# A change to a kernel

A Trainium2 kernel in raw Bass. Each change is traced through the code before it is run; then its result is given, and at the end why.

## The inputs

From the reference program:

~~~python
D_MODEL = 1024
BATCH = 1
SEQ = 1024
DEPTH = 2
DEC_BATCH = 8
DEC_SEQ = 8
PAST_LEN = 1024
PAGE_SIZE = 128
N_A_LAYERS = DEPTH // 2
N_B_LAYERS = DEPTH - N_A_LAYERS
D_CONV = D_MODEL
CONV_W = 3
N_HEADS = 16
HEAD_DIM = 64
D_ATT = N_HEADS * HEAD_DIM
D_PLE = 256
Q_BLOCK = 128
EPS = 1e-6
NEG_INF = -1e30
kernel_name = "yoco_shortconv_forgetting_attention_step"
_drawn_inputs = setup_inputs
def setup_inputs(seed: int = 0) -> dict:
    key = jax.random.key(seed)
    ks = jax.random.split(key, 24)
    f32 = jnp.float32
    n_pages = PAST_LEN // PAGE_SIZE
    n_pool = (5 * DEC_BATCH * n_pages) // 4
    nrm = lambda k, shape, s: jax.random.normal(k, shape, f32) * s
    x_prompt = nrm(ks[0], (BATCH, SEQ, D_MODEL), 1.0)
    x_sample = nrm(ks[1], (DEC_BATCH, DEC_SEQ, D_MODEL), 1.0)
    p_prompt = nrm(ks[2], (DEPTH, BATCH, SEQ, D_PLE), 1.0)
    p_sample = nrm(ks[3], (DEPTH, DEC_BATCH, DEC_SEQ, D_PLE), 1.0)
    state_conv = nrm(ks[4], (N_A_LAYERS, DEC_BATCH, CONV_W - 1, D_CONV), 1.0)
    cache_k = nrm(ks[5], (n_pool, PAGE_SIZE, N_HEADS, HEAD_DIM), 1.0)
    cache_v = nrm(ks[6], (n_pool, PAGE_SIZE, N_HEADS, HEAD_DIM), 1.0)
    head_bias = 2.0 + 4.0 * jax.random.uniform(ks[7], (N_HEADS,), f32)
    cache_logf = jax.nn.log_sigmoid(head_bias + nrm(ks[8], (n_pool, PAGE_SIZE, N_HEADS), 1.0))
    page_table = jax.random.permutation(ks[9], n_pool)[:DEC_BATCH * n_pages].reshape(
        DEC_BATCH, n_pages).astype(jnp.int32)
    norm_a = 1.0 + nrm(ks[10], (N_A_LAYERS, D_MODEL), 0.02)
    w_in_a = nrm(ks[11], (N_A_LAYERS, D_MODEL, 4 * D_CONV), D_MODEL ** -0.5)
    conv_w_a = nrm(ks[12], (N_A_LAYERS, CONV_W, D_CONV), CONV_W ** -0.5)
    w_out_a = nrm(ks[13], (N_A_LAYERS, D_CONV, D_MODEL), 0.5 * D_CONV ** -0.5)
    norm_kv = 1.0 + nrm(ks[14], (D_MODEL,), 0.02)
    w_kv = nrm(ks[15], (D_MODEL, 2 * D_ATT + N_HEADS), D_MODEL ** -0.5)
    b_f = 2.0 + 4.0 * jax.random.uniform(ks[16], (N_HEADS,), f32)
    norm_b = 1.0 + nrm(ks[17], (N_B_LAYERS, D_MODEL), 0.02)
    w_in_b = nrm(ks[18], (N_B_LAYERS, D_MODEL, 2 * D_ATT), D_MODEL ** -0.5)
    w_out_b = nrm(ks[19], (N_B_LAYERS, D_ATT, D_MODEL), 0.5 * D_ATT ** -0.5)
    w_ple_proj = nrm(ks[20], (DEPTH, D_PLE, D_MODEL), 0.5 * D_PLE ** -0.5)
    w_ple_gate = nrm(ks[21], (DEPTH, D_MODEL, D_MODEL), D_MODEL ** -0.5)
    norm_f = 1.0 + nrm(ks[22], (D_MODEL,), 0.02)
    return {
        "x_prompt": x_prompt, "x_sample": x_sample, "p_prompt": p_prompt, "p_sample": p_sample,
        "state_conv": state_conv, "cache_k": cache_k, "cache_v": cache_v, "cache_logf": cache_logf,
        "page_table": page_table,
        "norm_a": norm_a, "w_in_a": w_in_a, "conv_w_a": conv_w_a, "w_out_a": w_out_a,
        "norm_kv": norm_kv, "w_kv": w_kv, "b_f": b_f,
        "norm_b": norm_b, "w_in_b": w_in_b, "w_out_b": w_out_b,
        "w_ple_proj": w_ple_proj, "w_ple_gate": w_ple_gate, "norm_f": norm_f,
    }
def setup_inputs(seed=0):
    import zlib
    import numpy as np
    out = dict(_drawn_inputs(seed))
    spreads = {}
    factors = {'norm_kv': 2.871, 'norm_b': 8.0, 'norm_f': 2.824}
    for name, (base, spread) in spreads.items():
        noise = np.random.default_rng([zlib.crc32(name.encode()), seed]).standard_normal(out[name].shape)
        drawn = base * np.exp(spread * noise) if base else spread * noise
        out[name] = __import__('jax').numpy.asarray(drawn.astype(out[name].dtype))
    for name, factor in factors.items():
        out[name] = (out[name] * factor).astype(out[name].dtype)
    return out
~~~

## The kernel

This version passes the check below. Parts that the changes do not touch are left out, as marked.

~~~python
from contextlib import ExitStack
import numpy as np
import concourse.bass as bass
from concourse import mybir
F32 = mybir.dt.float32
F32R = mybir.dt.float32r
BF16 = mybir.dt.bfloat16
I32 = mybir.dt.int32
ALU = mybir.AluOpType
ACT = mybir.ActivationFunctionType
AXX = mybir.AxisListType.X
P = 128
D = 1024
KC = D // P
SEQ, DB, DS = 1024, 8, 8
NS = DB * DS
TT = SEQ + NS
PLE, PC = 256, 2
H, HD = 16, 64
NPAIR = H // 2
# ... lines 21 to 24 left out
SCALE = HD ** -0.5
# ... lines 26 to 30 left out
G_A, G_KV, G_B, G_F, G_CW, G_ST, G_N = 0, 1, 2, 3, 4, 7, 24
N_A1, N_A2, N_A3, N_F, N_B1, N_B2, N_B3, N_END = 0, 32, 40, 48, 49, 81, 89, 97
# ... lines 33 to 35 left out
B_B2 = B_B1 + 96
# ... lines 37 to 47 left out
PIECES = 48
assert sum(x[1] for x in STEPS if x[0] == "D") == PIECES
P_OFF = [sum((x + 1) * P for x in range(qb)) for qb in range(2 * QG + 1)]
# ... lines 51 to 57 stand in the diff
}
START = {name: n for per in LEAD.values() for name, n in per.items()}
def f(x):
    return x.bitcast(F32)
def program(nc, a, o, d):
    es = ExitStack()
    with es:
        def sb(ctx, name, shape, dt=F32):
            return ctx.enter_context(nc.sbuf_tensor(name, shape, dt))
        def sem(name):
            return es.enter_context(nc.semaphore(name))
        raw = sb(es, "w_raw", [P, 2, KC + PC, P])
        whi = sb(es, "w_hi", [P, 2, KC + PC, P], F32R)
        wlo = sb(es, "w_lo", [P, 2, KC + PC, P], F32R)
        ident = sb(es, "ident", [P, P])
        ones = sb(es, "ones", [P, P])
        tri = sb(es, "tri", [P, P])
        identb = sb(es, "identb", [P, P], BF16)
        maskb = sb(es, "maskb", [P, P], BF16)
        same = sb(es, "same", [NS, NS])
        maskQ = sb(es, "maskQ", [NS, NS], BF16)
# ... lines 79 to 84 stand in the diff
        sl.close()
        qd = sb(es, "qd", [P, NPAIR, DB, 2 * DS])
        knT = sb(es, "knT", [P, NPAIR, NS])
        zsS = sb(es, "zsS", [P, NPAIR, NS])
        vnew = sb(es, "vnew", [NS, D])
        lfn = sb(es, "lfn", [P, 9, H])
        cn = sb(es, "cn", [NS, H])
        sh = ExitStack()
# ... lines 93 to 119 stand in the diff
        QA = sb(s1, "QA", [P, 2, SEQ], F32R)
        QB = sb(s1, "QB", [HD + AUG, 2, SEQ], F32R)
        VS = sb(s1, "VS", [P, PAGES, 2, P], F32R)
# ... lines 123 to 127 left out
        zf = sb(s1, "zf", [P, TT])
        yT = sb(s1, "yT", [P, TT])
# ... lines 130 to 157 left out
        Osb = sb(s2, "Osb", [P, 2, P])
        s2.close()
# ... lines 160 to 176 stand in the diff
        sems = {k: sem(k) for k in names}
        def loaded(n0, per=2, i=0):
            return 32 * (n0 // 2 + 1) + 16 * per * i
        block = es.enter_context(nc.Block())
# ... lines 181 to 183 left out
        w_kv, w_in_b, w_out_b = wv(a["w_kv"]), wv(a["w_in_b"][0]), wv(a["w_out_b"][0])
# ... lines 185 to 194 left out
        o_yp = o["y_prompt"][0].rearrange("(t p) c -> p t c", p=P)
        o_ys = o["y_sample"].rearrange("b t c -> (b t) c")
# ... lines 197 to 203 left out
        def at_pair(t, j):
            return t[:, bass.ds(j, 1)]
        @block.sync
        def _(sp):
# ... lines 208 to 210 left out
            for src, r, n in ((a["norm_a"][0:1, :], G_A, 1), (row(a["norm_kv"]), G_KV, 1),
# ... lines 212 to 214 left out
                sp.dma_start(sZ[r:r + n, 0:D], src).then_inc(sems["in_rows"], 16)
            sp.dma_start(Y[:, 4:8, 0:D], x_p[:, 4:8, :]).then_inc(sems["in_x1"], 16)
            sp.dma_start(sA[0:NS, 0:D], x_s).then_inc(sems["in_x2"], 16)
# ... lines 218 to 224 left out
            def load(n, par, src, proj=None, cols=P):
                sp.wait_ge(sems["w_split"], START["w_split"] + n - 1)
                sp.sem_inc(sems["sp_step"], 1)
                if proj is None:
                    for c in (0, 4):
                        sp.dma_start(raw[:, par, c:c + 4, 0:cols], src[:, c:c + 4, :]).then_inc(sems[f"w_in{par}"], 16)
# ... lines 231 to 238 stand in the diff
                for dst, src in ((sA[:, 0:D], p_p[r][:, 0:4, :]), (sZ[:, 0:D], p_p[r][:, 4:8, :])):
                    sp.dma_start(dst.rearrange("p (t c) -> p t c", c=PLE), src).then_inc(sems[f"ple{r}_in"], 16)
                sp.dma_start(sU[0:NS, 0:PLE], p_s[r]).then_inc(sems[f"ple{r}_in"], 16)
# ... lines 242 to 245 left out
            with sp.Fori(0, KC) as j:
                for t in range(4):
                    load(4 * j + t, t % 2, w_in_a[:, :, bass.ds(A1_COLS[t] + P * j, P)])
                    with nc.allow_non_contiguous_dma(reason="16 log forget values per row"):
                        for pg in (2 * t, 2 * t + 1):
                            sp.dma_start(at_pair(LFP[:, pg], j).rearrange("p b h -> p (b h)"), cl[page(j, pg), :]).then_inc(sems["s_logf"], 16)
            load_out(N_A2, w_out_a)
# ... lines 253 to 260 stand in the diff
            for k in range(KC):
                sp.dma_start(d["x"][k], X[:, k, :]).then_inc(sems["x_parked"], 16)
            load(N_B1, N_B1 % 2, w_kv[:, :, 0:P])
# ... lines 264 to 279 left out
                sp.wait_ge(sems["kv_nat"], 6 * j + 3 * t + 3)
                sp.sem_inc(sems["sp_step"], 1)
                o_p, o_s = o_kv[t]
                sp.dma_start(o_p[:, :, bass.ds(P * j, P)], KN[:, 0:8, :]).then_inc(sems["kv_out"], 16)
                sp.dma_start(o_s[:, bass.ds(P * j, P)], KN[0:NS, 8, :]).then_inc(sems["kv_out"], 16)
# ... lines 285 to 295 left out
            def half1(j, more):
# ... lines 297 to 301 left out
                sp.wait_ge(sems["o_done"], START["o_done"] + 4 * j + 4)
                sp.sem_inc(sems["sp_step"], 1)
                sp.dma_start(d["y"][bass.ds(j, 1)].rearrange("a p n -> (a p) n"), yT[:, 0:SEQ]).then_inc(sems["y_out"], 16)
# ... lines 305 to 317 left out
            half1(NPAIR - 1, False)
            sp.wait_ge(sems["y_out"], START["y_out"] + 16 * NPAIR)
            sp.wait_ge(sems["kv_out"], START["kv_out"] + 64 * NPAIR)
# ... lines 321 to 326 stand in the diff
                    if pg == 0:
                        sp.wait_ge(sems["s_pv"], START["s_pv"] + b)
# ... lines 329 to 335 left out
                    sp.sem_inc(sems["sp_step"], 1)
                    sp.dma_start(Kr[:, pg, :], ck[rows, :]).then_inc(sems[f"k_in{pg}"], 16)
# ... lines 338 to 355 stand in the diff
        def _(g):
            g.memset(ones[:, :], 1.0)
            g.memset(ident[:, :], 0.0)
# ... lines 359 to 382 left out
            g.drain().then_inc(sems["const_ready"], 1)
            def gain(par, r, count, done=None):
# ... lines 385 to 412 left out
            for t in range(1, 4):
                gain_b1(0, t)
# ... lines 415 to 420 stand in the diff
                pe.sem_inc(sems[k], n)
            mm, tp = pe.matmul, pe.transpose
            def tile(n, par, bank, free, hr=None, k0=0, nk=KC, hi=Hhi, lo=Hlo):
                pe.wait_ge(sems["w_split"], START["w_split"] + n + 1)
# ... lines 425 to 435 left out
            pe.wait_ge(sems["const_ready"], 1)
# ... lines 437 to 440 left out
            for k in range(KC):
                for h_ in range(2):
                    if k == 0:
                        pe.wait_ge(sems[f"in_x{h_}"], 16)
                    else:
                        pe.wait_ge(sems[("x_act", "x_dve")[h_]], (k, 2 * k - 1)[h_])
                    for i in range(4):
                        last = tp(PS[:, h_, i * P:(i + 1) * P], Y[:, 4 * h_ + i, k * P:(k + 1) * P], ident[:, :])
                    last.then_inc(sems["x_turned"], 1)
# ... lines 450 to 456 stand in the diff
            with pe.Fori(0, KC) as j:
                for t in range(4):
                    free = [lambda b: pe.wait_ge(sems["dve_evac"], START["dve_evac"] + 6 * j - 3 + b + 1), lambda b: pe.wait_ge(sems["act_evac"], 6 * j + b + 1),
                            lambda b: pe.wait_ge(sems["dve_evac"], START["dve_evac"] + 6 * j + b + 1), lambda b: pe.wait_ge(sems["act_evac"], 6 * j + 3 + b + 1)][t]
                    tile(4 * j + t, t % 2, 0, free, hr=0)
            def out_tiles(n0, ed0, hr):
                with pe.Fori(0, KC // 2) as i:
                    for u in range(2):
                        tile(n0 + 2 * i + u, (n0 + u) % 2, 0,
                             lambda b: pe.wait_ge(sems["dve_evac"], START["dve_evac"] + ed0 + 6 * i + 3 * u - 3 + b + 1), hr=hr)
            def feed(r, n0, ea0, ed0, hr):
# ... lines 468 to 479 left out
                pe.wait_ge(sems["dve_evac"], START["dve_evac"] + ed0)
                with pe.Fori(0, KC // 2) as i:
                    for u in range(2):
                        n, par = n0 + 2 * i + u, (n0 + u) % 2
                        tile(n, par, 0, lambda b: pe.wait_ge(sems["act_evac"], ea0 + 6 * i + 3 * u - 3 + b + 1), hr=hr)
                        tile(n, par, 3, lambda b: pe.wait_ge(sems["dve_evac"], START["dve_evac"] + ed0 + 6 * i + 3 * u - 3 + b + 1),
                             k0=KC, nk=PC, hi=PTh, lo=PTl)
# ... lines 487 to 509 left out
            def dense_piece(j, half, p):
                i, b, k = 2 * half + p // 24, p % 24 // KC, p % KC
                g_ = 4 * j + 3 + i
                par = (N_B1 + 3 + i) % 2
                if p % 24 == 0:
                    pe.wait_ge(sems["w_split"], START["w_split"] + N_B1 + g_ + 1)
# ... lines 516 to 527 left out
                    pe.wait_ge(sems["staged"], 3 * j + (1, 3)[t])
                if i == 2:
                    pe.wait_ge(sems["kv_nat"], 6 * j + 3 * t + 1)
# ... lines 531 to 534 left out
                last.then_inc(sems["kv_turned"], 1)
# ... lines 536 to 540 left out
                    pe.wait_ge(sems["kq_lo"], 3 * j + 2 + hh)
# ... lines 542 to 555 left out
                    pe.wait_ge(sems["kv_nat"], 6 * j + 6 + 3 * hh)
                pe.wait_ge(sems["p_lo"], START["p_lo"] + 24 * j + u - 1)
# ... lines 558 to 566 left out
                    pe.wait_ge(sems["o_done"], START["o_done"] + 4 * j + 2 * hh + grp)
                    pe.wait_ge(sems["v_lo"], j + 1)
                pe.wait_ge(sems["p_lo"], START["p_lo"] + 24 * j + u + 1)
# ... lines 570 to 603 left out
            pe.wait_ge(sems["p_lo"], START["p_lo"] + 24 * NPAIR)
            pe.wait_ge(sems["o_done"], START["o_done"] + 4 * NPAIR)
# ... lines 606 to 630 left out
                pe.wait_ge(sems["s_osb"], START["s_osb"] + b)
# ... lines 632 to 654 left out
                    pe.wait_ge(sems["s_pt1"], START["s_pt1"] + 2 * b + 1 + s_)
# ... lines 656 to 665 left out
                pe.wait_ge(sems["s_osb"], START["s_osb"] + b + 1)
# ... lines 667 to 673 left out
                pe.wait_ge(sems["s_pt1"], START["s_pt1"] + 2 * b)
# ... lines 675 to 696 left out
            with pe.Fori(0, DB - 1) as b:
                sample_batch(b, True)
# ... lines 699 to 715 stand in the diff
            for k, n in LEAD["scalar"].items():
                act.sem_inc(sems[k], n)
            af = act.activation
            def w_hi(par, blocks, count=None, gained=None, nk=KC):
                if gained is None:
                    act.wait_ge(sems[f"w_in{par}"], count)
                else:
# ... lines 723 to 738 stand in the diff
                    af(rs[:, s:e], PS[:, 3 + b, 0:e - s], ACT.Sqrt, scale=1.0 / D, bias=small[:, 31:32]).then_inc(sems[f"n{r}_rt"], 1)
# ... lines 740 to 753 stand in the diff
                for t in range(4):
                    act.drain()
# ... lines 756 to 759 left out
                    if t in (0, 2):
                        act.wait_ge(sems["dve_evac"], START["dve_evac"] + 6 * j)
                        for b, (s, e) in enumerate(BLK):
                            act.wait_ge(sems["block_done"], START["block_done"] + 12 * j + 3 * t + b + 1)
                            if t == 0:
                                af(sA[:, s:e], PS[:, b, 0:e - s], ACT.Copy).then_inc(sems["act_evac"], 1)
                            else:
                                af(sZ[:, s:e], PS[:, b, 0:e - s], ACT.Silu).then_inc(sems["act_evac"], 1)
            peeled(act, KC, conv_layer)
            act.wait_ge(sems["dve_evac"], START["dve_evac"] + ED_A2)
            act.wait_ge(sems["block_done"], START["block_done"] + B_A2)
            split_hi(Y)
            def out_tiles(n0, b0):
                def body(i, last):
                    for u in range(2):
                        n = n0 + u + 1
                        if last and u == 1:
                            w_hi(n % 2, b0 + 21, loaded(n, 2, 3), nk=KC + PC)
                        else:
                            w_hi(n % 2, b0 + 6 * i + 3 * u, loaded(n, 2, i))
                peeled(act, KC // 2, body)
            def feed(r, n0, b0, ed0, next_hi):
                for g_ in range(6):
# ... lines 783 to 785 left out
                    af(PTh[:, c, h_ * 512:h_ * 512 + n], PS[:, 3 + h_, 0:n], ACT.Copy).then_inc(sems[f"ple{r}_hi"], 1)
                act.wait_ge(sems["dve_evac"], START["dve_evac"] + ed0)
                act.wait_ge(sems["block_done"], START["block_done"] + b0)
                split_hi(X)
                def body(i, last):
                    for u in range(2):
# ... lines 792 to 794 left out
                        else:
                            w_hi((n0 + u + 1) % 2, b0 + 12 * i + 6 * u, loaded(n0 + u + 1, 2, i), nk=KC + PC)
                        act.wait_ge(sems["x_sum"], START["x_sum"] + 8 * r + 2 * i + u - 1)
# ... lines 798 to 813 stand in the diff
            act.wait_ge(sems["x_parked"], 16 * KC)
            for b, (s, e) in enumerate(BLK):
                act.wait_ge(sems["block_done"], START["block_done"] + B_F + b + 1)
                af(fl[:, s:e], PS[0:H, b, 0:e - s], ACT.Identity, bias=bf_col[:, 0:1]).then_inc(sems["act_evac"], 1)
# ... lines 818 to 821 left out
            af(fm[:, :], fe[:, :], ACT.Ln, bias=1.0).then_inc(sems["f_ln"], 1)
# ... lines 823 to 827 left out
            def exp_scores(j, hh, qb):
                n = (qb + 1) * P
                act.wait_ge(sems["rowmax"], 16 * j + 8 * hh + qb + 1)
                af(Pb[:, P_OFF[qb]:P_OFF[qb + 1]], score_bank(qb)[:, 0:n], ACT.Exp, bias=small[:, qb:qb + 1],
                   accum_out=small[:, 8 + qb:9 + qb]).then_inc(sems["exp"], 1)
            def p_hi(j, hh, grp, kb):
# ... lines 834 to 836 left out
                act.wait_ge(sems["pv"], START["pv"] + 24 * j + u - 1)
                af(pTh[:, kb % 2, q0 * P:512], PS[:, 5 + kb % 2, q0 * P:512], ACT.Copy).then_inc(sems["p_hi"], 1)
# ... lines 839 to 845 stand in the diff
                for half in range(2):
                    af(KA[64 * half:64 * half + 64, hh, :], stK[64 * hh:64 * hh + 64, 0:SEQ], ACT.Copy)
# ... lines 848 to 851 left out
            def evacuate(j, half, i, b, attend):
                g_ = 4 * j + 3 + i
                s, e = BLK[b]
                if i == 0 and b == 0:
                    act.wait_ge(sems["o_done"], START["o_done"] + 4 * j)
                if i == 1 and b == 0 and attend:
                    act.wait_ge(sems["kq_lo"], 3 * j + 3)
                if i == 2 and b == 0 and attend:
                    act.wait_ge(sems["kv_turned"], 6 * j + 6)
                if i == 3 and b == 0:
                    act.wait_ge(sems["kq_lo"], 3 * j + 6)
                act.wait_ge(sems["block_done"], START["block_done"] + B_B1 + 3 * g_ + b + 1)
                af((zf, stK, stQ, stQ)[i][:, s:e], PS[:, b, 0:e - s], ACT.Copy,
                   scale=SCALE if i == 2 else 1.0).then_inc(sems["act_evac"], 1)
                if b < NB - 1:
# ... lines 867 to 874 stand in the diff
                    q_hi(0)
                    act.drain().then_inc(sems["kq_hi"], 1)
            leaves = [{7: (0, 0), 15: (0, 1), 23: (0, 2), 31: (1, 0), 39: (1, 1), 47: (1, 2)},
                      {7: (2, 0), 15: (2, 1), 23: (2, 2), 37: (3, 0), 39: (3, 1), 47: (3, 2)}]
            def beside(j, half, p, attend, more):
# ... lines 880 to 882 left out
                if half == 0 and p == 4 and attend:
                    act.wait_ge(sems["kv_nat"], 6 * j + 6)
                    act.wait_ge(sems["pv"], START["pv"] + 24 * j)
                    af(VS[:, :, :, 0:HD], KN[:, 0:8, :].rearrange("p t (h n) -> p t h n", h=2), ACT.Copy).then_inc(sems["v_hi"], 1)
                if half == 1 and p == 0 and more:
                    k_hi(0)
                    act.drain().then_inc(sems["kq_hi"], 1)
# ... lines 890 to 895 left out
                    act.drain().then_inc(sems["kq_hi"], 1)
# ... lines 897 to 926 left out
            def sample_batch(b, more):
# ... lines 928 to 940 left out
                for r in (0, 2, 4):
                    bank, s_, k0 = P_ROUNDS[r]
                    act.wait_ge(sems["s_back"], 5 * b + r + 1)
                    if k0 == PAGES:
                        af(PsT[0:NS, :, 8, :], PS[0:NS, bank, 0:2 * P].rearrange("p (s n) -> p s n", s=2), ACT.Copy).then_inc(sems["s_pt0"], 1)
                    else:
                        af(PsT[:, s_, k0:k0 + 4, :].rearrange("p t n -> p (t n)"), PS[:, bank, :], ACT.Copy).then_inc(sems["s_pt0"], 1)
                if more:
# ... lines 949 to 974 stand in the diff
                ve.sem_inc(sems[k], n)
            tt_, ts_, stt = ve.tensor_tensor, ve.tensor_scalar, ve.scalar_tensor_tensor
# ... lines 977 to 982 stand in the diff
                ve.wait_ge(sems["x_turned"], 3 * k + 2)
# ... lines 984 to 995 stand in the diff
                ve.drain()
            def h_lo(src, k, h0):
                ve.wait_ge(sems["h_hi"], h0 + k + 1)
                tt_(Hlo[:, k, :], src, f(Hhi[:, k, :]), ALU.subtract).then_inc(sems["h_ready"], 1)
            def normed(r, gain, h0):
                reciprocals(r)
                for k in range(KC + 1):
# ... lines 1003 to 1018 stand in the diff
                    if last and t == 3:
                        w_lo(N_A2 % 2, N_A2)
                    else:
                        w_lo((t + 1) % 2, 4 * j + t + 1)
                    ve.drain()
                    if t == 1:
                        for b, (s, e) in enumerate(BLK):
# ... lines 1026 to 1032 left out
                            ins.then_inc(sems["dve_evac"], 1)
# ... lines 1034 to 1051 left out
                    if t == 3:
                        for b, (s, e) in enumerate(BLK):
                            ve.wait_ge(sems["block_done"], START["block_done"] + 12 * j + 9 + b + 1)
                            tt_(at_pair(Y, j).rearrange("p a n -> p (a n)")[:, s:e], PS[:, b, 0:e - s], sC[:, s:e],
                                ALU.mult).then_inc(sems["dve_evac"], 1)
            peeled(ve, KC, conv_layer)
            def split_lo(src, h0):
                for k in range(KC):
                    h_lo(src[:, k, :], k, h0)
# ... lines 1061 to 1071 stand in the diff
                peeled(ve, KC // 2, body)
            def feed(r, n0, b0, ea0, h0):
                for g_ in range(6):
                    ve.wait_ge(sems[f"ple{r}_hi"], g_ + 1)
                    c, h_ = divmod(g_, 3)
                    n = 512 if h_ < 2 else NS
# ... lines 1078 to 1083 stand in the diff
                        if last and u == 1:
                            if r == 0:
                                w_lo(n % 2, N_F)
                        else:
                            w_lo(n % 2, n + 2 * i, nk=KC + PC)
                        for b, (s, e) in enumerate(BLK):
                            ve.wait_ge(sems["act_evac"], ea0 + 6 * i + 3 * u + b + 1)
                            ve.wait_ge(sems["block_done"], START["block_done"] + b0 + 12 * i + 6 * u + 3 + b + 1)
# ... lines 1092 to 1104 stand in the diff
            ve.memset(one16[:, :], 1.0)
            ve.wait_ge(sems["f_ln"], 1)
            stt(out=lfT[:, :], in0=fl[:, :], scalar=0.0, in1=fm[:, :], op0=ALU.min, op1=ALU.subtract)
# ... lines 1108 to 1118 left out
            ve.tensor_copy(lf8[:, :, :], lfn[0:NS, 8, :].unsqueeze(1).to_broadcast([NS, DB, H])).then_inc(sems["s_lf8"], 1)
# ... lines 1120 to 1135 left out
            def p_lo(j, hh, grp, kb):
# ... lines 1137 to 1140 left out
                    ALU.subtract).then_inc(sems["p_lo"], 1)
# ... lines 1142 to 1146 left out
                tt_(yT[hs, cols], yT[hs, cols], zf[hs, cols], ALU.mult).then_inc(sems["o_done"], 1)
            def keep_part(j, t, i):
                if i == 0:
                    ve.wait_ge(sems["kv_out"], START["kv_out"] + 64 * j + 32 * t)
                    if t == 0:
                        ve.wait_ge(sems["v_hi"], j)
                ve.wait_ge(sems["kv_turned"], 6 * j + 3 * t + i + 1)
                if i < 2:
                    x, n = TURN_PARTS[i][0], len(TURN_PARTS[i])
                    ve.tensor_copy(KN[:, x:x + n, :].rearrange("p t n -> p (t n)"), PS[:, 5 + i, 0:n * P]).then_inc(sems["kv_nat"], 1)
# ... lines 1157 to 1161 left out
                    ve.drain().then_inc(sems["kv_nat"], 1)
# ... lines 1163 to 1174 left out
            def beside(j, half, p, attend, more):
# ... lines 1176 to 1178 left out
                if half == 0 and p == 6 and attend:
                    ve.wait_ge(sems["v_hi"], j + 1)
                    tt_(VS[:, :, :, HD:], KN[:, 0:8, :].rearrange("p t (h n) -> p t h n", h=2),
                        f(VS[:, :, :, 0:HD]), ALU.subtract).then_inc(sems["v_lo"], 1)
                if half == 1 and p == 2 and more:
                    ve.wait_ge(sems["kq_hi"], 3 * j + 4)
                    k_lo(0)
                    ve.tensor_copy(at_pair(knT, j + 1).rearrange("p a n -> p (a n)"), stK[:, SEQ:])
                    ve.drain().then_inc(sems["kq_lo"], 1)
                if half == 1 and p == 27 and more:
                    ve.wait_ge(sems["kq_hi"], 3 * j + 5)
                    q_lo(0)
                    q_sample(j + 1, 0)
                    ve.drain().then_inc(sems["kq_lo"], 1)
                if half == 1 and p == 34 and more:
                    ve.wait_ge(sems["kq_hi"], 3 * j + 6)
                    k_lo(1)
                    q_lo(1)
# ... lines 1197 to 1209 stand in the diff
                for step in STEPS:
                    if step[0] == "S":
# ... lines 1212 to 1241 left out
            ve.wait_ge(sems["y_out"], START["y_out"] + 16 * NPAIR)
            ve.wait_ge(sems["kv_out"], START["kv_out"] + 64 * NPAIR)
# ... lines 1244 to 1247 left out
                               PS[:, 1, :].rearrange("p (i n) -> p i n", i=4)).then_inc(sems["s_kt1"], 1)
# ... lines 1249 to 1263 left out
            def sample_batch(b, more):
# ... lines 1265 to 1283 left out
                    ve.tensor_copy(PsT[:, s_, k0:k0 + 4, :].rearrange("p t n -> p (t n)"), PS[:, bank, :]).then_inc(sems["s_pt1"], 1)
# ... lines 1285 to 1290 left out
                ve.drain().then_inc(sems["s_osb"], 1)
# ... lines 1292 to 1303 left out
            ve.tensor_copy(onesr[:, :], ones[0:NS, 0:1].to_broadcast([NS, 512]))
            ve.drain()
# ... lines 1306 to 1336 stand in the diff
OUTS = [("y_prompt", (1, SEQ, D)), ("y_sample", (DB, DS, D)), ("conv_prompt", (1, 1, CW - 1, D)),
        ("k_prompt", (1, SEQ, H, HD)), ("v_prompt", (1, SEQ, H, HD)), ("logf_prompt", (1, SEQ, H)),
        ("conv_sample", (1, DB, CW - 1, D)), ("k_sample", (DB, DS, H, HD)), ("v_sample", (DB, DS, H, HD)),
# ... lines 1340 to 1359 left out
~~~

## The check

Each version is built for the chip and then run in the instruction-level simulator with its race detector on. The run must end, and the outputs must be finite and agree with the reference within bounds. A version can fail by a data race, a semaphore race, a deadlock, NaN or inf, wrong values, a read of memory that it has not written, or a refusal by the build. The simulator fills memory that was never written with NaN and refuses most reads of bytes that still belong to an earlier tile. The race detector takes semaphore waits and drains, with what follows from them, as order. Queue order serves between TensorE's matmuls and transposes, except in the row-tile case below; on another engine it does not order a compute instruction's write after an earlier compute instruction's read, whatever the distance. It also counts as data races, when nothing orders them, two engines on one PSUM bank and 32-partition quadrant, reads included; two matmuls from different row tiles of one tiling mode into one bank and quadrant; and two Pool instructions in which different Q7 cores both read or both write the same 16 partitions, the cores being counted from each operand's start partition. A wait on an engine's compute instruction covers its earlier compute instructions. Most reads of SBUF or PSUM bytes last written under another tensor's name are refused, padding included.

## Change 1, to the kernel above

~~~diff
--- before.py
+++ after.py
@@ -51,7 +51,7 @@
 P_ROUNDS = [(2, 0, 0), (3, 0, 4), (4, 0, PAGES), (5, 1, 0), (7, 1, 4)]
 LEAD = {
     "tensor": {"block_done": 6, "score": 1, "turned": 1, "pv": 1, "s_score": 2, "s_pv": 1},
-    "vector": {"w_split": 2, "x_sum": 2, "dve_evac": 6, "o_done": 1, "p_lo": 1, "s_kt1": 1, "s_pt1": 1, "s_osb": 1,
+    "vector": {"n0_acc": 2, "n1_acc": 2, "n2_acc": 2, "w_split": 2, "x_sum": 2, "dve_evac": 6, "o_done": 1, "p_lo": 1, "s_kt1": 1, "s_pt1": 1, "s_osb": 1,
                "s_out": 1},
     "scalar": {"exp": 1, "s_kt0": 1, "s_exp": 1, "s_pt0": 1},
     "sync": {"kv_out": 16, "y_out": 16},
@@ -79,6 +79,7 @@
         GT = sb(es, "GT", [P, KC, G_N])
         bf_col = sb(es, "bf_col", [H, 1])
         pt = sb(es, "pt", [1, DB * PAGES], I32)
+        rt = sb(es, "rt", [P, 9])
         small = sb(es, "small", [P, 32])
         sl = ExitStack()
         LFP = sb(sl, "LFP", [P, PAGES, DB, H])
@@ -93,27 +94,25 @@
         Hhi = sb(sh, "Hhi", [P, KC, TT], F32R)
         Hlo = sb(sh, "Hlo", [P, KC, TT], F32R)
         sa = ExitStack()
-        X = sb(sa, "X", [P, KC, TT])
-        Y = sb(sa, "Y", [P, KC, TT])
         sA = sb(sa, "scrA", [P, TT])
         sU = sb(sa, "scrU", [P, 2 + SEQ + DB * (DS + 2)])
         sC = sb(sa, "scrC", [P, TT])
         sZ = sb(sa, "scrZ", [P, TT])
         uc = sb(sa, "uc", [P, KC, 18])
-        sa.close()
-        Up = sU[:, 0:2 + SEQ]
-        Us = sU[:, 2 + SEQ:].rearrange("p (b t) -> p b t", b=DB)
-        ss, sq = sC, [sA, sZ]
-        rs = sC
+        X = sb(sa, "X", [P, KC, TT])
+        sy = ExitStack()
+        Y = sb(sy, "Y", [P, KC, TT])
+        sy.close()
         sp_ = ExitStack()
-        Xp = sb(sp_, "X_again", [P, KC, TT])
         PTh = sb(sp_, "PTh", [P, PC, TT], F32R)
         PTl = sb(sp_, "PTl", [P, PC, TT], F32R)
         sg = sb(sp_, "sg", [P, 2, TT])
         sp_.close()
-        pn = sA
-        pn2 = sZ
-        pnS = sU
+        sa.close()
+        Up = sU[:, 0:2 + SEQ]
+        Us = sU[:, 2 + SEQ:].rearrange("p (b t) -> p b t", b=DB)
+        ss, rs = sC, sC
+        sq = [[sU[:, 0:TT], sZ[:, :]], [sA[:, :], sZ[:, :]], [sA[:, :], sZ[:, :]]]
         s1 = ExitStack()
         KA = sb(s1, "KA", [P, 2, SEQ], F32R)
         KB = sb(s1, "KB", [HD + AUG, 2, SEQ], F32R)
@@ -160,17 +159,20 @@
         PS = es.enter_context(nc.psum_tensor("PS", [P, 8, 512], F32))
         flat = PS[:, :, :].rearrange("p b n -> p (b n)")
         S = flat[:, 3 * 512:6 * 512]
+        uc_rows = Y[0:18, 6, 0:D]
+        def y_rows(tt):
+            return Y[:, tt, 0:D] if tt < 8 else sU[0:NS, 0:D]
         def score_bank(qb):
             return PS[:, 3 + qb % 2, :] if qb < 4 else S
         names = (
             "const_ready sp_step in_rows in_x0 in_x1 in_x2 w_in0 w_in1 w_gained w_hi w_split block_done act_evac dve_evac "
             "h_hi h_ready g_turned g_ready x_turned x_act x_dve x_sum x_parked x_back y_back y_merged out_dma "
             "uc_turned uc_act uc_out f_raw f_abs f_exp f_ln f_lf f_turned f_nat f_aug f_augdma "
-            "staged kv_turned kv_nat kv_out kq_hi kq_lo v_hi v_lo z_exp z_done y_used "
+            "staged kv_turned kv_nat kv_out kq_hi kq_lo v_hi v_lo z_done "
             "score rowmax exp rinv p_begun p_norm turned p_hi p_lo pv o_up o_done y_out "
             "s_table s_logf s_rest s_lf8 s_cn s_cnsb s_restsb s_restout s_restin qd_zero s_prep s_kturn s_kt0 s_kt1 s_score "
             "s_all s_max s_exp s_back s_pt0 s_pt1 s_pv s_osb s_yturn s_out aug_in0 aug_in1 "
-                        "y_norm y_turned y_act y_dve y_dma0 y_dma1").split()
+                        "y_norm y_turned y_act y_dve y_dma y_sq y_root y_inv").split()
         names += [f"{k}{i}" for i in range(PAGES) for k in ("k_in", "v_in")]
         names += [f"n{r}_{k}" for r in range(3) for k in ("sq", "acc", "ps", "rt", "tmp")]
         names += [f"ple{r}_{k}" for r in range(2) for k in ("in", "turned", "hi", "lo")]
@@ -231,8 +233,8 @@
                 else:
                     sp.dma_start(raw[:, par, 0:KC, :], src).then_inc(sems[f"w_in{par}"], 16)
                     sp.dma_start(raw[:, par, KC:, :], proj).then_inc(sems[f"w_in{par}"], 16)
-            def load_out(n0, w):
-                with sp.Fori(0, KC // 2) as i:
+            def load_out(n0, w, first=0):
+                with sp.Fori(first, KC // 2) as i:
                     for u in range(2):
                         load(n0 + 2 * i + u, (n0 + u) % 2, w[:, :, bass.ds(2 * P * i + P * u, P)])
             def load_feed(n0, r):
@@ -253,8 +255,8 @@
             sp.wait_ge(sems["dve_evac"], START["dve_evac"] + ED_A2)
             load_feed(N_A3, 0)
             sp.wait_ge(sems["uc_act"], 2)
-            sp.dma_start(o["conv_prompt"][0, 0], sC[0:2, 0:D]).then_inc(sems["uc_out"], 16)
-            sp.dma_start(o["conv_sample"][0].rearrange("b w c -> (b w) c"), sC[2:18, 0:D]).then_inc(sems["uc_out"], 16)
+            sp.dma_start(o["conv_prompt"][0, 0], uc_rows[0:2, :]).then_inc(sems["uc_out"], 16)
+            sp.dma_start(o["conv_sample"][0].rearrange("b w c -> (b w) c"), uc_rows[2:18, :]).then_inc(sems["uc_out"], 16)
             with nc.allow_non_contiguous_dma(reason="the last 16 columns of w_kv"):
                 load(N_F, N_F % 2, w_kv[:, :, 2 * D:2 * D + H], cols=H)
             sp.wait_ge(sems["x_sum"], START["x_sum"] + 8)
@@ -321,6 +323,11 @@
             sp.dma_start(f(RT[:, :, :]), d["rest"]).then_inc(sems["s_restin"], 16)
             for pg in range(PAGES):
                 sp.dma_start(Kr[:, pg, :], ck[page(0, pg), :]).then_inc(sems[f"k_in{pg}"], 16)
+            for u in range(2):
+                load(N_B2 + u, (N_B2 + u) % 2, w_out_b[:, :, P * u:P * u + P])
+            sp.wait_ge(sems["o_done"], START["o_done"] + 4 * NPAIR)
+            for k in range(KC):
+                sp.dma_start(Y[:, k, 0:SEQ], d["y"][k]).then_inc(sems["y_back"], 16)
             def value_pages(b):
                 for pg in range(PAGES):
                     rows = page(b, pg)
@@ -338,18 +345,14 @@
             value_pages(DB - 1)
             sp.wait_ge(sems["s_out"], START["s_out"] + DB)
             for k in range(KC):
-                sp.dma_start(Y[:, k, 0:SEQ], d["y"][k]).then_inc(sems["y_back"], 16)
-            for k in range(KC):
                 sp.dma_start(X[:, k, :], d["x"][k]).then_inc(sems["x_back"], 16)
-            load_out(N_B2, w_out_b)
+            load_out(N_B2, w_out_b, 1)
             load_feed(N_B3, 1)
             for tt in range(9):
-                n = P if tt < 8 else NS
                 sp.wait_ge(sems["y_act"], tt + 1)
                 sp.wait_ge(sems["y_dve"], tt + 1)
-                sp.dma_start(o_yp[:, tt, :] if tt < 8 else o_ys, Y[0:n, tt % 2, 0:D]).then_inc(sems[f"y_dma{tt % 2}"], 16)
-            sp.wait_ge(sems["y_dma0"], 80)
-            sp.wait_ge(sems["y_dma1"], 64)
+                sp.dma_start(o_yp[:, tt, :] if tt < 8 else o_ys, y_rows(tt)).then_inc(sems["y_dma"], 16)
+            sp.wait_ge(sems["y_dma"], 16 * 9)
             sp.wait_ge(sems["out_dma"], 32)
             sp.wait_ge(sems["uc_out"], 32)
         @block.gpsimd
@@ -415,6 +418,9 @@
             with g.Fori(0, NPAIR - 1) as j:
                 iteration(j, True)
             iteration(NPAIR - 1, False)
+            for k in range(KC):
+                g.wait_ge(sems["n2_sq"], k + 1)
+                g.tensor_scalar(X[:, k, :], X[:, k, :], GT[:, k, G_F:G_F + 1], 1.0, ALU.mult, ALU.mult).then_inc(sems["y_norm"], 1)
         @block.tensor
         def _(pe):
             for k, n in LEAD["tensor"].items():
@@ -450,7 +456,7 @@
                 pe.wait_ge(sems["in_x2"], 16) if k == 0 else pe.wait_ge(sems["x_dve"], 2 * k)
                 tp(PS[:, 2, 0:NS], sA[0:NS, k * P:(k + 1) * P], ident[0:NS, 0:NS]).then_inc(sems["x_turned"], 1)
             def norm_sum(r):
-                pe.wait_ge(sems[f"n{r}_acc"], KC - 1)
+                pe.wait_ge(sems[f"n{r}_acc"], START[f"n{r}_acc"] + KC)
                 for b, (s, e) in enumerate(BLK):
                     mm(PS[:, 3 + b, 0:e - s], ones[:, :], ss[:, s:e], start=True, stop=True).then_inc(sems[f"n{r}_ps"], 1)
             norm_sum(0)
@@ -699,17 +705,21 @@
             sample_batch(DB - 1, False)
             out_tiles(N_B2, ED_B2, 32)
             feed(1, N_B3, EA_B3, ED_B3, 40)
-            norm_sum(2)
-            pe.wait_ge(sems["y_norm"], KC)
             pe.wait_ge(sems["dve_evac"], START["dve_evac"] + ED_END)
             pe.wait_ge(sems["act_evac"], EA_END)
+            pe.wait_ge(sems["n2_acc"], START["n2_acc"] + KC)
+            for tt in range(9):
+                n = P if tt < 8 else NS
+                last = mm(PS[0:n, 7, tt:tt + 1], ss[:, tt * P:tt * P + n], ones[:, 0:1], start=True, stop=True)
+            last.then_inc(sems["y_sq"], 1)
+            pe.wait_ge(sems["y_norm"], KC)
             for tt in range(9):
                 n = P if tt < 8 else NS
                 for c in range(2):
-                    if tt:
-                        pe.wait_ge(sems[("y_act", "y_dve")[c]], tt)
+                    if tt >= 2:
+                        pe.wait_ge(sems[("y_act", "y_dve")[c]], tt - 1)
                     for i in range(4):
-                        last = tp(PS[0:n, c, i * P:(i + 1) * P], X[:, 4 * c + i, tt * P:tt * P + n], ident[:, :])
+                        last = tp(PS[0:n, 2 * (tt % 2) + c, i * P:(i + 1) * P], X[:, 4 * c + i, tt * P:tt * P + n], ident[:, :])
                     last.then_inc(sems["y_turned"], 1)
         @block.scalar
         def _(act):
@@ -723,16 +733,19 @@
                     act.wait_ge(sems["w_gained"], gained)
                 act.wait_ge(sems["block_done"], START["block_done"] + blocks)
                 af(whi[:, par, 0:nk, :], raw[:, par, 0:nk, :], ACT.Copy).then_inc(sems["w_hi"], 1)
-            for k in range(KC):
-                act.wait_ge(sems["x_turned"], 3 * k + 1)
-                af(X[:, k, 0:512], PS[:, 0, :], ACT.Copy).then_inc(sems["x_act"], 1)
+            def square(r, k, par):
+                act.wait_ge(sems[f"n{r}_acc"], START[f"n{r}_acc"] + k - 1)
+                af(sq[r][par], at_pair(X, k).rearrange("p a n -> p (a n)"), ACT.Square).then_inc(sems[f"n{r}_sq"], 1)
+            act.wait_ge(sems["const_ready"], 1)
+            for k in range(KC + 1):
+                if k < KC:
+                    act.wait_ge(sems["x_turned"], 3 * k + 1)
+                    af(X[:, k, 0:512], PS[:, 0, :], ACT.Copy).then_inc(sems["x_act"], 1)
+                    act.drain()
+                if k:
+                    act.wait_ge(sems["x_dve"], 2 * k)
+                    square(0, k - 1, (k - 1) % 2)
             w_hi(0, -3, loaded(0))
-            def squares(r, x_ok):
-                for k in range(KC):
-                    x_ok(k)
-                    if k >= 3:
-                        act.wait_ge(sems[f"n{r}_acc"], k - 2)
-                    af(ss[:, :] if k == 0 else sq[k % 2][:, :], X[:, k, :], ACT.Square).then_inc(sems[f"n{r}_sq"], 1)
             def roots(r):
                 for b, (s, e) in enumerate(BLK):
                     act.wait_ge(sems[f"n{r}_ps"], b + 1)
@@ -740,14 +753,10 @@
             def normed_hi(r):
                 for k in range(KC):
                     act.wait_ge(sems[f"n{r}_tmp"], k + 1)
-                    af(Hhi[:, k, :], sq[k % 2][:, :], ACT.Copy).then_inc(sems["h_hi"], 1)
+                    af(Hhi[:, k, :], sq[r][k % 2], ACT.Copy).then_inc(sems["h_hi"], 1)
             def split_hi(src):
                 for k in range(KC):
                     af(Hhi[:, k, :], src[:, k, :], ACT.Copy).then_inc(sems["h_hi"], 1)
-            act.wait_ge(sems["const_ready"], 1)
-            act.wait_ge(sems["x_turned"], 3 * KC)
-            act.drain()
-            squares(0, lambda k: act.wait_ge(sems["x_dve"], 2 * k + 2))
             roots(0)
             normed_hi(0)
             def conv_layer(j, last):
@@ -798,16 +807,16 @@
                         for b, (s, e) in enumerate(BLK):
                             act.wait_ge(sems["block_done"], START["block_done"] + b0 + 12 * i + 6 * u + b + 1)
                             af(sg[:, u, s:e], PS[:, b, 0:e - s], ACT.Sigmoid).then_inc(sems["act_evac"], 1)
+                        act.wait_ge(sems["x_sum"], START["x_sum"] + 8 * r + 2 * i + u + 1)
+                        square(r + 1, 2 * i + u, u)
                 peeled(act, KC // 2, body)
             out_tiles(N_A2, B_A2)
             for c in range(2):
                 act.wait_ge(sems["uc_turned"], c + 1)
-                af(sC[0:18, c * 512:(c + 1) * 512], PS[0:18, 6 + c, :], ACT.Copy).then_inc(sems["uc_act"], 1)
+                af(uc_rows[:, c * 512:(c + 1) * 512], PS[0:18, 6 + c, :], ACT.Copy).then_inc(sems["uc_act"], 1)
             act.drain()
             feed(0, N_A3, B_A3, ED_A3, lambda blocks: w_hi(N_F % 2, blocks, gained=1))
             act.drain()
-            act.wait_ge(sems["uc_out"], 32)
-            squares(1, lambda k: act.wait_ge(sems["x_sum"], START["x_sum"] + k + 1))
             roots(1)
             act.wait_ge(sems["block_done"], START["block_done"] + B_F)
             normed_hi(1)
@@ -839,7 +848,7 @@
             def o_up(j, hh, grp):
                 act.wait_ge(sems["pv"], START["pv"] + 24 * j + 12 * hh + (4, 12)[grp])
                 if hh == 0 and grp == 0:
-                    act.wait_ge(sems["z_done"], j + 1)
+                    act.wait_ge(sems["y_out"], START["y_out"] + 16 * j)
                 hs = slice(64 * hh, 64 * hh + 64)
                 af(yT[hs, 512 * grp:512 * grp + 512], PS[64:128, 7, :], ACT.Copy).then_inc(sems["o_up"], 1)
             def k_hi(hh):
@@ -867,8 +876,7 @@
                     return
                 if i == 0:
                     act.drain()
-                    act.wait_ge(sems["y_out"], START["y_out"] + 16 * j)
-                    af(yT[:, :], zf[:, :], ACT.Exp, scale=-1.0).then_inc(sems["z_exp"], 1)
+                    af(zf[:, :], zf[:, :], ACT.Silu).then_inc(sems["z_done"], 1)
                 else:
                     act.drain().then_inc(sems["staged"], 1)
                 if i == 2:
@@ -949,26 +957,25 @@
                     keep_keys(b + 1, 2)
             for pg in range(3):
                 keep_keys(0, pg)
+            w_hi(N_B2 % 2, B_B2 - 3, loaded(N_B2))
             with act.Fori(0, DB - 1) as b:
                 sample_batch(b, True)
             sample_batch(DB - 1, False)
             act.drain()
             act.wait_ge(sems["y_back"], 16 * KC)
             act.wait_ge(sems["y_merged"], 1)
-            w_hi(N_B2 % 2, B_B2 - 3, loaded(N_B2))
             split_hi(Y)
             out_tiles(N_B2, B_B2)
             feed(1, N_B3, B_B3, ED_B3, None)
             act.drain()
-            squares(2, lambda k: act.wait_ge(sems["x_sum"], START["x_sum"] + 8 + k + 1))
-            roots(2)
-            act.drain()
+            act.wait_ge(sems["y_sq"], 1)
+            for n, c in ((P, slice(0, 8)), (NS, slice(8, 9))):
+                af(rt[0:n, c], PS[0:n, 7, c], ACT.Sqrt, scale=1.0 / D, bias=small[0:n, 31:32]).then_inc(sems["y_root"], 1)
+            act.wait_ge(sems["y_inv"], 1)
             for tt in range(9):
                 n = P if tt < 8 else NS
                 act.wait_ge(sems["y_turned"], 2 * tt + 1)
-                if tt >= 2:
-                    act.wait_ge(sems[f"y_dma{tt % 2}"], 16 * (tt // 2))
-                af(Y[0:n, tt % 2, 0:512], PS[0:n, 0, :], ACT.Copy).then_inc(sems["y_act"], 1)
+                af(y_rows(tt)[:, 0:512], PS[0:n, 2 * (tt % 2), :], ACT.Copy, scale=rt[0:n, tt:tt + 1]).then_inc(sems["y_act"], 1)
         @block.vector
         def _(ve):
             for k, n in LEAD["vector"].items():
@@ -977,6 +984,11 @@
             def w_lo(par, n, nk=KC):
                 ve.wait_ge(sems["w_hi"], n + 1)
                 tt_(wlo[:, par, 0:nk, :], raw[:, par, 0:nk, :], f(whi[:, par, 0:nk, :]), ALU.subtract).then_inc(sems["w_split"], 1)
+            def add_square(r, k, par):
+                ve.wait_ge(sems[f"n{r}_sq"], k + 1)
+                tt_(ss[:, :], ss[:, :], sq[r][par], ALU.add)
+                ve.drain().then_inc(sems[f"n{r}_acc"], 1)
+            ve.memset(ss[:, :], 0.0)
             ve.wait_ge(sems["g_turned"], 1)
             ve.tensor_copy(GT[:, :, :].rearrange("p k n -> p (k n)"), PS[:, 7, 0:KC * G_N]).then_inc(sems["g_ready"], 1)
             for k in range(KC):
@@ -984,12 +996,10 @@
                 ve.tensor_copy(X[:, k, 512:SEQ], PS[:, 1, :]).then_inc(sems["x_dve"], 1)
                 ve.wait_ge(sems["x_turned"], 3 * k + 3)
                 ve.tensor_copy(X[:, k, SEQ:], PS[:, 2, 0:NS]).then_inc(sems["x_dve"], 1)
+                if k:
+                    add_square(0, k - 1, (k - 1) % 2)
+            add_square(0, KC - 1, 1)
             w_lo(0, 0)
-            def sum_squares(r):
-                for k in range(1, KC):
-                    ve.wait_ge(sems[f"n{r}_sq"], k + 1)
-                    tt_(ss[:, :], ss[:, :], sq[k % 2][:, :], ALU.add).then_inc(sems[f"n{r}_acc"], 1)
-                    ve.drain()
             def reciprocals(r):
                 ve.wait_ge(sems[f"n{r}_rt"], NB)
                 ve.reciprocal(rs[:, :], rs[:, :])
@@ -1003,16 +1013,15 @@
                     ve.drain()
                     if k < KC:
                         if gain is None:
-                            tt_(sq[k % 2][:, :], X[:, k, :], rs[:, :], ALU.mult).then_inc(sems[f"n{r}_tmp"], 1)
+                            tt_(sq[r][k % 2], X[:, k, :], rs[:, :], ALU.mult).then_inc(sems[f"n{r}_tmp"], 1)
                         else:
-                            stt(out=sq[k % 2][:, :], in0=X[:, k, :], scalar=GT[:, k, gain:gain + 1], in1=rs[:, :],
+                            stt(out=sq[r][k % 2], in0=X[:, k, :], scalar=GT[:, k, gain:gain + 1], in1=rs[:, :],
                                 op0=ALU.mult, op1=ALU.mult).then_inc(sems[f"n{r}_tmp"], 1)
                     if k:
                         ve.drain()
-                        h_lo(sq[(k - 1) % 2][:, :], k - 1, h0)
+                        h_lo(sq[r][(k - 1) % 2], k - 1, h0)
             ve.memset(Up[:, 0:2], 0.0)
             ve.drain()
-            sum_squares(0)
             normed(0, G_A, 0)
             def conv_layer(j, last):
                 for t in range(4):
@@ -1061,11 +1070,13 @@
             def add_x(m, ps_, s, e):
                 x = at_pair(X, m).rearrange("p a n -> p (a n)")[:, s:e] if not isinstance(m, int) else X[:, m, s:e]
                 return tt_(x, x, ps_, ALU.add)
-            def out_tiles(n0, b0):
+            def out_tiles(n0, b0, x_back=False):
                 def body(i, last):
                     for u in range(2):
                         n = n0 + u + 1
                         w_lo(n % 2, n + 2 * i, nk=KC + PC if last and u == 1 else KC)
+                        if x_back:
+                            ve.wait_ge(sems["x_back"], 32 * i + 16 * u + 16)
                         for b, (s, e) in enumerate(BLK):
                             ve.wait_ge(sems["block_done"], START["block_done"] + b0 + 6 * i + 3 * u + b + 1)
                             add_x(2 * i + u, PS[:, b, 0:e - s], s, e).then_inc(sems["dve_evac"], 1)
@@ -1078,6 +1089,8 @@
                     tt_(PTl[:, c, h_ * 512:h_ * 512 + n], PS[:, 3 + h_, 0:n], f(PTh[:, c, h_ * 512:h_ * 512 + n]),
                         ALU.subtract).then_inc(sems[f"ple{r}_lo"], 1)
                 split_lo(X, h0)
+                ve.memset(ss[:, :], 0.0)
+                ve.drain()
                 def body(i, last):
                     for u in range(2):
                         n = n0 + u + 1
@@ -1092,13 +1105,13 @@
                             tt_(sg[:, u, s:e], sg[:, u, s:e], PS[:, 3 + b, 0:e - s], ALU.mult).then_inc(sems["dve_evac"], 1)
                         ve.drain()
                         add_x(2 * i + u, sg[:, u, :], 0, TT).then_inc(sems["x_sum"], 1)
+                        add_square(r + 1, 2 * i + u, u)
                 peeled(ve, KC // 2, body)
             split_lo(Y, 8)
             out_tiles(N_A2, B_A2)
             ve.drain()
             feed(0, N_A3, B_A3, EA_A3, 16)
             ve.drain()
-            sum_squares(1)
             normed(1, None, 24)
             ve.wait_ge(sems["f_raw"], 1)
             stt(out=fu[:, :], in0=fl[:, :], scalar=-1.0, in1=fl[:, :], op0=ALU.mult, op1=ALU.min).then_inc(sems["f_abs"], 1)
@@ -1197,13 +1210,7 @@
                     q_sample(j + 1, 1)
                     ve.drain().then_inc(sems["kq_lo"], 1)
                 if half == 0 and attend and p == 25:
-                    ve.wait_ge(sems["z_exp"], j + 1)
-                    ts_(yT[:, :], yT[:, :], 1.0, None, ALU.add)
-                    ve.drain()
-                    ve.reciprocal(yT[:, :], yT[:, :])
-                    ve.drain()
-                    tt_(zf[:, :], zf[:, :], yT[:, :], ALU.mult)
-                    ve.drain().then_inc(sems["z_done"], 1)
+                    ve.wait_ge(sems["z_done"], j + 1)
                     ve.tensor_copy(at_pair(zsS, j).rearrange("p a n -> p (a n)"), zf[:, SEQ:])
             def half_pair(j, half, more):
                 p = 0
@@ -1306,31 +1313,26 @@
             prepare(0)
             for pg in range(3):
                 keep_keys(0, pg)
+            w_lo(N_B2 % 2, N_B2)
             with ve.Fori(0, DB - 1) as b:
                 sample_batch(b, True)
             sample_batch(DB - 1, False)
             ve.drain()
             ve.tensor_copy(Y[:, :, SEQ:], zsS[:, :, :])
             ve.drain().then_inc(sems["y_merged"], 1)
-            w_lo(N_B2 % 2, N_B2)
             split_lo(Y, 32)
-            ve.wait_ge(sems["x_back"], 16 * KC)
-            out_tiles(N_B2, B_B2)
+            out_tiles(N_B2, B_B2, x_back=True)
             ve.drain()
             feed(1, N_B3, B_B3, EA_B3, 40)
             ve.drain()
-            sum_squares(2)
-            reciprocals(2)
-            ve.drain()
-            for k in range(KC):
-                stt(out=X[:, k, :], in0=X[:, k, :], scalar=GT[:, k, G_F:G_F + 1], in1=rs[:, :],
-                    op0=ALU.mult, op1=ALU.mult).then_inc(sems["y_norm"], 1)
+            ve.wait_ge(sems["y_root"], 2)
+            ve.reciprocal(rt[:, 0:8], rt[:, 0:8])
+            ve.reciprocal(rt[0:NS, 8:9], rt[0:NS, 8:9])
+            ve.drain().then_inc(sems["y_inv"], 1)
             for tt in range(9):
                 n = P if tt < 8 else NS
                 ve.wait_ge(sems["y_turned"], 2 * tt + 2)
-                if tt >= 2:
-                    ve.wait_ge(sems[f"y_dma{tt % 2}"], 16 * (tt // 2))
-                ve.tensor_copy(Y[0:n, tt % 2, 512:D], PS[0:n, 1, :]).then_inc(sems["y_dve"], 1)
+                ts_(y_rows(tt)[:, 512:D], PS[0:n, 2 * (tt % 2) + 1, :], rt[0:n, tt:tt + 1], None, ALU.mult).then_inc(sems["y_dve"], 1)
 INS = ["x_prompt", "x_sample", "p_prompt", "p_sample", "state_conv", "cache_k", "cache_v", "cache_logf",
        "page_table", "norm_a", "w_in_a", "conv_w_a", "w_out_a", "norm_kv", "w_kv", "b_f", "norm_b",
        "w_in_b", "w_out_b", "w_ple_proj", "w_ple_gate", "norm_f"]
~~~

### Trace

1. The hunks in order:
 - `LEAD` gives `n0_acc`..`n2_acc` a lead of 2.
 - `rt` [P, 9] is added.
 - The layout is now `sA, sU, sC, sZ, uc, X, Y`. `PTh, PTl, sg` overlay `Y` and `X_again` is gone. `ss` and `rs` stay `sC`, and `sq` becomes a list per norm whose first entry is `[sU[:, 0:TT], sZ[:, :]]`.
 - `uc_rows` and `y_rows` are added, and semaphores are renamed.
 - `load_out` takes a first index. The conv-state output leaves from `uc_rows`.
 - `N_B2` weights and `Y` are loaded before the sample loop, and the output DMAs share `y_dma`.
 - Pool scales `X` by `G_F`.
 - PE sums with `START + KC`, does the last sum as 9 column matmuls in bank 7, and double-buffers the last transposes in banks 0 to 3.
 - ACT squares while `X` is produced. The `uc_out` wait is removed, Silu replaces Exp, and the last root goes into `rt`.
 - DVE memsets `ss`, gains `add_square`, loses `sum_squares`, waits `x_back` per chunk, and scales the final rows by `rt`.

2. Do the accumulate semaphores count correctly? DVE gives 2 at the start. `square(r, k, par)` waits for `START + k - 1`: 1 for k=0, 2 for k=1, 3 for k=2, 9 for k=7. Trip k=2 therefore waits for `add_square` of k=0, which read the same `sq` half. `add_square` ends with `ve.drain().then_inc(...)`, so the read is over. The final value is 10, which is `START + KC` in `norm_sum`. This closes.

3. Norm 0, first trips. ACT writes `sU` at k=0, `sZ` at k=1, `sU` at k=2. `sZ` held the gain rows. Square 1 waits for `x_dve` 4, and DVE increments `x_dve` only after `ve.wait_ge(sems["g_turned"], 1)`, so PE has read those rows. `sA` still holds the sample x rows, and `sq[0]` avoids it. DVE copies `X` halves, ACT drains its own half and waits for `2*k`. `ss` is memset in DVE order before the first add. Does the add see the memset without a drain? The wait on `g_turned` and the copies stand between, and the Trainium skill's page on the Vector engine says one intervening DVE op removed the stale read; the race detector's view turns on DVE order, which `n0_sq` does not clearly give. Left as a small doubt.

4. What else lives in `sU` around norm 0? `Up = sU[:, 0:2 + SEQ]`, and its left padding is set by `ve.memset(Up[:, 0:2], 0.0)`. After the change DVE runs:
 - `add_square(0, KC - 1, 1)`, `w_lo(0, 0)`;
 - `ve.memset(Up[:, 0:2], 0.0)`, `ve.drain()`;
 - `normed(0, G_A, 0)`.
 Inside `normed` the target is `stt(out=sq[r][k % 2], ...)` with r=0. At k=0 that is `sU[:, 0:TT]`, columns 0 to 1087, which includes columns 0 and 1. The same happens at k=2, 4 and 6. Before the change the target was `sA` or `sZ`, so the zeros survived.

5. Is the padding zeroed again before use? The only printed memset of `Up` stands before `normed`. The conv layer's DVE body for t=1 and t=2 has left-out lines, which the change does not touch. A zeroing that the old code needed only once stands outside the loop. On the printed lines, columns 0 and 1 keep `normed` of chunk 6, tokens 0 and 1, for every j. These are finite values of order one.

6. Effect: with `CONV_W = 3`, prompt token 0 takes columns 0 and 1 as its left context and token 1 takes column 1. Both should be zero. The gated conv output of tokens 0 and 1 is then wrong in all 1024 channels. `k_prompt`, `v_prompt` and `y_prompt` for those rows change by a large fraction of their size, and later causal rows attend to them. Nothing raises an error; the bytes carry the name `scrU` throughout.

7. The conv-state rows. `PTh`, `PTl`, `sg` take 3 x 8704 = 26112 bytes from the start of `Y`. `Y[.., 6, ..]` starts at 6 x 4352 = 26112, so `uc_rows` does not overlap them. The ACT write follows ACT's waits for block A2, and so DVE's `split_lo(Y, 8)`. The read-out DMA was covered by `act.wait_ge(sems["uc_out"], 32)`, now removed. Who overwrites `Y` chunk 6 next? Counting from `sA`: 4352 + 4424 + 4352 + 4352 + 576 + 34816 = 52872, so the rows lie at about 78984 to 83079. `sa.close()` comes before `s1`, which starts at that base; `KA`, `KB`, `QA`, `QB`, `VS`, `zf`, `yT` and left-out tensors follow. Which `s1` tensor reaches those bytes stands in left-out lines. The next printed wait on `uc_out` is SP's last. The Trainium skill's DMA page says completion is not FIFO per issuing engine. A race of that DMA read against an attention write is possible, but which write collides rests on left-out lines.

8. Early `Y` load: SP waits for `y_out` for all pairs and `o_done`, so `d["y"]` is written and the `s1` readers are through. Whether the sample tensors of `s2` reach `Y` depends on left-out lines; moving `Y` to the end of the stack fits keeping it clear. Undecided.

9. Early weights: ACT runs `w_hi(N_B2 % 2, B_B2 - 3, ...)` and DVE `w_lo(N_B2 % 2, N_B2)` before the sample loop. SP's `load(N_B2 + u)` waits for `w_split` `START + N_B2 + u - 1`; u=1 needs N_B2 - 1 splits done besides the lead, which the earlier tiles give. `load_out(..., 1)` goes on at i=1. This closes.

10. Feed: ACT's `square(r + 1, ...)` waits for the current `x_sum`, which DVE gives before `add_square` waits for `n_sq`. No cycle. `sA` and `sZ` held PLE rows, but PE's turning precedes the PTh copies, so they are free. `ss` is memset and drained first.

11. Silu: ACT drains, rewrites `zf` in place and increments `z_done`; DVE waits `z_done` at p=25 before the attention multiplies. `o_up` now waits for `y_out` at `START + 16*j`, covering reuse of `yT`. Closes.

12. Tail: Pool waits `n2_sq` k+1, after ACT's read of `X`, and touches SBUF only. PE waits `y_norm` 8. Bank 7 is written by 9 non-accumulating columns, then read by ACT after `y_sq`, while PE writes banks 0 to 3. For tt=2 PE waits `y_act` 1 and `y_dve` 1, freeing banks 0 and 1. `rt` rows 0:64 of column 8 are written, inverted and read with n = 64. Each output row has its own buffer, so no DMA wait is needed. Closes.

13. Weighing: step 4 is certain on the printed lines on every schedule: the conv's zero padding is overwritten by norm 0 and yields finite wrong results. The removed `uc_out` wait in step 7 would be met earlier, but which write collides there rests on left-out lines. Forecast: the run ends with values outside the bounds, with a data race as the alternative.

Verdict before the run: it gives wrong values (chance of passing: 5 in 100).

### Result

The version failed with a semaphore race.

~~~text
SemaphoreRace: DVE (I-8399) waits for semaphore $123 x_back >= 16, which can be met by SP (I-1281) (incremented it to 16) and also by SP (I-1288) (incremented it to 128): on hardware the wait may pass after either.
~~~

## Trying a fix

SP's eight loads of `X` each add 16 to `x_back`, and nothing orders their completions. I-1281 took the count to 16 and I-1288 to 128; DVE's I-8399 waits for 16. Any of the eight can supply that 16, so chunk 0 need not have landed. The change set this off with `32 * i + 16 * u + 16`: while all eight loads may be in flight, every value below 128 is ambiguous. The repair must count all eight. Chaining the loads on SP would also do, but delays the weights queued behind them; one semaphore per chunk does not fit the loop index. The wait stays after the weight split. The other printed total, `y_dma` 144, is sound. Step 4's padding fault is independent; zeroing after `normed` cures it too.

~~~diff
--- before.py
+++ after.py
@@ -1021,7 +1021,7 @@
                         ve.drain()
                         h_lo(sq[r][(k - 1) % 2], k - 1, h0)
+            normed(0, G_A, 0)
             ve.memset(Up[:, 0:2], 0.0)
             ve.drain()
-            normed(0, G_A, 0)
             def conv_layer(j, last):
                 for t in range(4):
@@ -1077,5 +1077,5 @@
                         w_lo(n % 2, n + 2 * i, nk=KC + PC if last and u == 1 else KC)
                         if x_back:
-                            ve.wait_ge(sems["x_back"], 32 * i + 16 * u + 16)
+                            ve.wait_ge(sems["x_back"], 16 * KC)
                         for b, (s, e) in enumerate(BLK):
                             ve.wait_ge(sems["block_done"], START["block_done"] + b0 + 6 * i + 3 * u + b + 1)
~~~

A wait for 128 needs all eight loads, so no subset can meet it. SP issues them without waiting for this DVE code, so no cycle arises. After `normed`, the last reads of `sU` are covered by `h_hi` and drains, so the zeros land safely and remain for the convolution. No space or count changes. The remaining risk is a later fault in the new tail, or an overlap resting on left-out lines. Chance of passing: 77 in 100.

The patched version passed the check.

The patched version passed the check and was not run on a chip. Waiting for all eight loads cures the fault; the per-chunk start that the change wanted is given up, and its early `N_B2` and `Y` loads stay. Neither hunk was run alone, so the padding hunk is not proven. `y_dma` is not "The other printed total": `y_back` and `x_parked` also wait for `16 * KC`. The loop-index objection assumes the left-out `peeled`.

## Why change 1 failed

The deciding rule is on the Trainium skill's DMA page: when DMAs in flight share a semaphore, early engine completions of a later one fill the count of an earlier. Before the change, `ve.wait_ge(sems["x_back"], 16 * KC)` before `out_tiles` protected these lines.

A chip can be harmed: `add_x` reads and writes a chunk of `X` in place, so it may use stale bytes, or a late load may overwrite the sum (not run).

The trace in hindsight. Step 1 listed "waits `x_back` per chunk" and no later step visited it, although step 7 cites the DMA page's sentence that completion is not FIFO per issuing engine. SP's printed loop of `.then_inc(sems["x_back"], 16)` beside DVE's wait was enough.

Steps 4 to 6 found a second fault, which the printed lines support: `normed(0, G_A, 0)` writes `sU` after `Up[:, 0:2]` is zeroed. The patched version zeroes it afterwards. The failing run stopped at the semaphore race, so no run showed the wrong values.

Step 7's possible race over `uc_rows` did not show: the patched version still has no ACT wait for `uc_out`, and its run reported no race. Step 3's doubt has an answer there: `square(0, 0, 0)` waits for `x_dve` 2, which DVE gives after the `memset` of `ss`, so the wait for `n0_sq` orders the first add after that `memset`. Step 2 miscounts: for k=7 the wait `START + k - 1` is 8, not 9; the final value 10 is right, and the step still closes. Step 9 miscounts: for u=1 the wait is `START + N_B2`, so N_B2 splits besides the lead; it still closes. Step 13 forecast a failure of the wrong kind.

To carry over. When a wait for a whole batch of DMAs becomes one wait per chunk on the same semaphore, check whether several of those DMAs are in flight at once; if so, that semaphore's count shows a chunk to have landed only when it takes in every load on that semaphore that can be in flight with it.
